# A change to a kernel

A Trainium2 kernel in raw Bass. Each change is traced through the code before it is run; then its result is given, and at the end why.

## The inputs

From the reference program:

~~~python
D_MODEL = 1024
BATCH = 1
SEQ = 1024
DEPTH = 1
DEC_BATCH = 8
DEC_SEQ = 16
PAST_LEN = 256
CHUNK = 64
MIX_WIDTH = D_MODEL
POOL_WIDTH = MIX_WIDTH // 2
POOL_GROUPS = 4
POOL_GROUP_DIM = POOL_WIDTH // POOL_GROUPS
POOL_WINDOWS = (2, 4, 8, 16)
POOL_HIST = max(POOL_WINDOWS) - 1
GMLP_WIDTH = MIX_WIDTH - POOL_WIDTH
GMLP_HEADS = 4
GMLP_HEAD_DIM = GMLP_WIDTH // GMLP_HEADS
GMLP_CHUNK = 128
PEER_HEADS = 8
PEER_NKEYS = 128
PEER_EXPERTS = PEER_NKEYS * PEER_NKEYS
PEER_TOPK = 16
PEER_DKEY = 256
PEER_DHALF = PEER_DKEY // 2
PEER_BLOCK = 256
N_MOD = 6
EPS = 1e-6
kernel_name = "hybrid_pool_gmlp_peer_stream_step"
_drawn_inputs = setup_inputs
def setup_inputs(seed: int = 0) -> dict:
    key = jax.random.key(seed)
    ks = jax.random.split(key, 24)
    f32 = jnp.float32
    nrm = lambda k, shape, s: (jax.random.normal(k, shape, f32) * s).astype(f32)
    D = D_MODEL
    return {
        "x_prompt": nrm(ks[0], (BATCH, SEQ, D), 1.0),
        "x_sample": nrm(ks[1], (DEC_BATCH, DEC_SEQ, D), 1.0),
        "cache_pool": nrm(ks[2], (DEPTH, DEC_BATCH, POOL_HIST, POOL_WIDTH), 1.0),
        "c_prompt": nrm(ks[3], (BATCH, D), 1.0),
        "c_sample": nrm(ks[4], (DEC_BATCH, D), 1.0),
        "w_ada": nrm(ks[5], (DEPTH, D, N_MOD * D), 0.5 * D ** -0.5),
        "b_ada": nrm(ks[6], (DEPTH, N_MOD * D), 0.01),
        "g_norm1": 1.0 + nrm(ks[7], (DEPTH, D), 0.02),
        "w_in": nrm(ks[8], (DEPTH, D, POOL_WIDTH + 2 * GMLP_WIDTH), D ** -0.5),
        "pool_w": nrm(ks[9], (DEPTH, POOL_GROUPS, POOL_GROUP_DIM, POOL_GROUP_DIM), POOL_GROUP_DIM ** -0.5),
        "pool_scale": 1.0 + nrm(ks[10], (DEPTH, POOL_WIDTH), 0.02),
        "gmlp_norm_g": 1.0 + nrm(ks[11], (DEPTH, GMLP_WIDTH), 0.02),
        "gmlp_ws": nrm(ks[12], (DEPTH, GMLP_HEADS, GMLP_CHUNK, GMLP_CHUNK), GMLP_CHUNK ** -0.5),
        "gmlp_bs": nrm(ks[13], (DEPTH, GMLP_HEADS, GMLP_CHUNK), 0.02),
        "w_out": nrm(ks[14], (DEPTH, MIX_WIDTH, D), MIX_WIDTH ** -0.5),
        "g_norm2": 1.0 + nrm(ks[15], (DEPTH, D), 0.02),
        "peer_wq": nrm(ks[16], (DEPTH, D, PEER_HEADS * PEER_DKEY), D ** -0.5),
        "peer_keys": nrm(ks[17], (DEPTH, PEER_HEADS, 2, PEER_NKEYS, PEER_DHALF), PEER_DHALF ** -0.5),
        "peer_u": nrm(ks[18], (DEPTH, PEER_EXPERTS, D), D ** -0.5),
        "peer_v": nrm(ks[19], (DEPTH, PEER_EXPERTS, D), PEER_HEADS ** -0.5),
        "g_final": 1.0 + nrm(ks[20], (D,), 0.02),
    }
def setup_inputs(seed=0):
    import zlib
    import numpy as np
    out = dict(_drawn_inputs(seed))
    spreads = {}
    factors = {'b_ada': 4.083,
     'g_norm1': 2.884,
     'pool_scale': 8.0,
     'gmlp_norm_g': 7.663,
     'gmlp_bs': 22.408,
     'g_norm2': 24.644,
     'g_final': 8.916}
    for name, (base, spread) in spreads.items():
        noise = np.random.default_rng([zlib.crc32(name.encode()), seed]).standard_normal(out[name].shape)
        drawn = base * np.exp(spread * noise) if base else spread * noise
        out[name] = __import__('jax').numpy.asarray(drawn.astype(out[name].dtype))
    for name, factor in factors.items():
        out[name] = (out[name] * factor).astype(out[name].dtype)
    return out
~~~

## The kernel

This version passes the check below. Parts that the changes do not touch are left out, as marked.

~~~python
import concourse.bass as bass
from concourse import mybir
from contextlib import ExitStack
F32 = mybir.dt.float32
F32R = mybir.dt.float32r
BF16 = mybir.dt.bfloat16
U32 = mybir.dt.uint32
ALU = mybir.AluOpType
ACT = mybir.ActivationFunctionType
AX = mybir.AxisListType
P = 128
D = 1024
KD = D // P
HALF = 512
PROMPT_TILES = 8
TILES = 9
STREAMS, STEP = 8, 16
HIST = 15
ZW = 1536
GROUPS = 4
# ... lines 21 to 27 left out
EPS = 1e-6
MODS = 6
SHIFT1, SCALE1, GATE1, SHIFT2, SCALE2, GATE2 = range(MODS)
class Order:
    def __init__(self, eng, sem):
        self.eng, self.sem, self.base, self.n = eng, sem, 0, 0
    def loop(self, base):
        self.base, self.n = base, 0
    def mark(self, ins):
        ins.then_inc(self.sem, 1)
        self.n += 1
    def settle(self):
        self.eng.wait_ge(self.sem, self.base + self.n)
    def then(self, ins):
        self.mark(ins)
        self.settle()
def sems(nc, ctx, stage, names):
    made = {n: ctx.enter_context(nc.semaphore(f"{stage}_{n}")) for n in names.split()}
    return type("Sems", (), made)
def wait(eng, sem, value):
    if not isinstance(value, int) or value > 0:
        eng.wait_ge(sem, value)
def sbuf(nc, ctx, name, shape, dtype=F32):
# ... lines 51 to 58 stand in the diff
        c_rows = sbuf(nc, mem, "c_rows", [NC, D])
        c_silu = sbuf(nc, mem, "c_silu", [NC, D])
        cT = sbuf(nc, mem, "cT", [P, KD, 16])
        ident = sbuf(nc, mem, "ident_a", [P, P])
        selector = sbuf(nc, mem, "selector", [NC, 2, P])
        bias = sbuf(nc, mem, "bias", [NC, MODS * D])
        norm_g = sbuf(nc, mem, "norm_g", [P, 2, D])
        w = [sbuf(nc, mem, f"w_ada{s}", [P, KD, HALF]) for s in range(3)]
        rows = [sbuf(nc, mem, f"mod_row{s}", [NC, HALF]) for s in range(2)]
        spread = sbuf(nc, mem, "mod_spread", [P, 2, MODS, D])
        cT_ps = psum(nc, mem, "cT_ps", [P, KD, 16])
        rows_ps = [psum(nc, mem, f"rows_ps{s}", [NC, HALF]) for s in range(2)]
        spread_ps = [psum(nc, mem, f"spread_ps{s}", [P, 2, HALF]) for s in range(2)]
        w_loaded = [S.w0, S.w1, S.w2]
        w_view = w_ada.rearrange("(k p) n -> p k n", p=P)
        CONSTS = 16 * 5
        block = mem.enter_context(nc.Block())
        @block.sync
        def _(sp):
            sp.dma_start(c_rows[0:1, :], c_prompt).then_inc(S.consts, 16)
            sp.dma_start(c_rows[1:NC, :], c_sample).then_inc(S.consts, 16)
            sp.dma_start(ident[:, :], ident_in).then_inc(S.consts, 16)
            sp.dma_start(selector[:, :, :], selector_in).then_inc(S.consts, 16)
            sp.dma_start(bias[:, :], b_ada.partition_broadcast(NC)).then_inc(S.consts, 16)
            for c in range(CHUNKS):
                if c >= 3:
                    sp.wait_ge(S.rows_ps, c - 2)
                sp.dma_start(w[c % 3][:, :, :], w_view[:, :, c * HALF:(c + 1) * HALF]).then_inc(w_loaded[c % 3], 16)
# ... lines 87 to 92 stand in the diff
            nc.scalar.activation(c_silu[:, :], c_rows[:, :], ACT.Silu).then_inc(S.silu, 1)
            for m in range(MODS):
                act.wait_ge(S.spread, 2 * m + 2)
                act.dma_start(mod_rows[:, m, :, :].rearrange("k p n -> p k n"), spread[:, :, m, :])\
                    .then_inc(S.stored, 16)
            act.wait_ge(S.stored, 16 * MODS)
        @block.vector
        def _(dve):
            dve.wait_ge(S.cT_ps, 1)
            nc.vector.tensor_copy(cT[:, :, 0:NC], cT_ps[:, :, 0:NC]).then_inc(S.cT, 1)
            def finish(c):
                m, half = c // 2, slice(c % 2 * HALF, (c % 2 + 1) * HALF)
                dve.wait_ge(S.spread_ps, c + 1)
                if m in (SCALE1, SCALE2):
                    for kind in range(2):
                        last = nc.vector.scalar_tensor_tensor(
                            out=spread[:, kind, m, half], in0=spread_ps[c % 2][:, kind, :], scalar=1.0,
                            in1=norm_g[:, m // 3, half], op0=ALU.add, op1=ALU.mult)
                else:
                    last = nc.vector.tensor_copy(spread[:, :, m, half], spread_ps[c % 2][:, :, :])
                last.then_inc(S.spread, 1)
# ... lines 114 to 125 left out
        def _(pe):
# ... lines 127 to 132 left out
            def spread_rows(c):
# ... lines 134 to 136 left out
                for kind in range(2):
                    last = nc.tensor.matmul(spread_ps[c % 2][:, kind, :], selector[:, kind, :], rows[c % 2][:, :],
                                            start=True, stop=True)
                last.then_inc(S.spread_ps, 1)
            for c in range(CHUNKS):
                pe.wait_ge(w_loaded[c % 3], (c // 3 + 1) * 16)
                if c >= 2:
                    pe.wait_ge(S.rows, c - 1)
                for k in range(KD):
                    last = nc.tensor.matmul(rows_ps[c % 2][:, :], cT[:, k, 0:NC], w[c % 3][:, k, :],
                                            start=k == 0, stop=k == KD - 1)
                last.then_inc(S.rows_ps, 1)
# ... lines 149 to 164 stand in the diff
        hist = sbuf(nc, mem, "hist", [STREAMS * HIST, HALF])
        pool_w_sb = sbuf(nc, mem, "pool_w_sb", [P, GROUPS, P])
        pool_scale_sb = sbuf(nc, mem, "pool_scale_sb", [P, GROUPS])
        gmlp_g_sb = sbuf(nc, mem, "gmlp_g_sb", [P, HALF])
        ws = sbuf(nc, mem, "ws", [P, 2, GROUPS, P])
        wmT = sbuf(nc, mem, "wmT", [P, 2, GROUPS, P])
# ... lines 171 to 416 stand in the diff
                               "gated_vector gated_pool place_ps placed out0 out1 dve pool")
    HP = HEADS * 2
    WIDE, NARROW = 4, 12
    NW = WIDE * TOPK
    SUMS = NW + NARROW * 4
    with ExitStack() as mem:
        wq_sb = [sbuf(nc, mem, f"wq_sb{b}", [P, KD, HALF]) for b in range(4)]
        keysT = sbuf(nc, mem, "keysT", [P, HP, NKEYS])
        ident = sbuf(nc, mem, "ident_c", [P, P])
        h2T = sbuf(nc, mem, "h2T", [P, KD, P])
        q = sbuf(nc, mem, "q", [P, 4, P])
        qT = sbuf(nc, mem, "qT", [P, HP, P])
# ... lines 429 to 457 left out
        stored = [S.out0, S.out1]
# ... lines 459 to 476 left out
        def periods(eng, choose, place):
            choose(0, True)
            for t in (1,):
                choose(t, True)
                place(t - 1)
            with eng.Fori(2, TILES - 1) as t:
                choose(t, True)
                place(t - 1)
            choose(TILES - 1, False)
            place(TILES - 2)
            place(TILES - 1)
# ... lines 488 to 770 left out
    S = sems(nc, ctx, "exp", "passed consts zero h0 h1 h_split h_used u0 u1 gates vld uT_ps uT_hi uT_lo act_ps gelu "
                             "m m_hi m_lo v_hi v_lo y_ps y_free")
# ... lines 773 to 779 left out
        ident = sbuf(nc, mem, "ident_d", [P, P])
# ... lines 781 to 792 left out
        uT_ps = psum(nc, mem, "uT_ps", [P, KD, P])
# ... lines 794 to 1006 left out
def finishing(nc, ctx, g_final, mod_rows, x1_rows, ff, y_prompt, y_sample):
    S = sems(nc, ctx, "fin", "consts power x0 x1 x_free sumsq mean rstd y0 y1 dve sum")
    with ExitStack() as mem:
        gate2 = sbuf(nc, mem, "gate2", [P, 2, D])
        g = sbuf(nc, mem, "g_final_sb", [P, D])
        power = sbuf(nc, mem, "power_e", [P, 1])
        x1 = [sbuf(nc, mem, f"x1_{s}", [P, D]) for s in range(2)]
        y = [sbuf(nc, mem, f"y{s}", [P, D]) for s in range(2)]
        squares = sbuf(nc, mem, "squares_e", [P, D])
        sumsq = sbuf(nc, mem, "sumsq_e", [P, 1])
        mean = sbuf(nc, mem, "mean_e", [P, 1])
        rstd = sbuf(nc, mem, "rstd_e", [P, 1])
        loaded, stored = [S.x0, S.x1], [S.y0, S.y1]
        block = mem.enter_context(nc.Block())
        def tiles(eng, tile):
            tile(0, 0, 0)
            tile(1, 0, 1)
            with eng.Fori(1, PROMPT_TILES // 2) as i:
                for s in range(2):
                    tile(i * 2 + s, i, s)
            tile(PROMPT_TILES, PROMPT_TILES // 2, 0, sample=True)
# ... lines 1028 to 1031 left out
            def tile(t, i, s, sample=False):
                sp.wait_ge(S.x_free, t + 1)
                sp.dma_start(x1[s][:, :], x1_rows[bass.ds(t, 1), :, :].rearrange("a p d -> p (a d)"))\
                    .then_inc(loaded[s], 16)
# ... lines 1036 to 1041 left out
            def tile(t, i, s, sample=False):
                pool.wait_ge(S.mean, t + 1)
                pool.tensor_tensor(rstd[:, :], mean[:, :], power[:, :], ALU.pow).then_inc(S.rstd, 1)
# ... lines 1045 to 1047 left out
            def tile(t, i, s, sample=False):
                act.wait_ge(S.sum, t + 1)
                nc.scalar.activation(squares[:, :], y[s][:, :], ACT.Square, accum_out=sumsq[:, :]).then_inc(S.sumsq, 1)
                act.wait_ge(S.dve, t * 2 + 2)
                if sample:
                    dst = y_sample.rearrange("b t d -> (b t) d")
                else:
                    dst = y_prompt[0, bass.ds(t * P, P), :]
                act.dma_start(dst, y[s][:, :]).then_inc(stored[s], 16)
# ... lines 1057 to 1060 left out
        def _(dve):
            dve.wait_ge(S.consts, 32)
            def tile(t, i, s, sample=False):
# ... lines 1064 to 1069 left out
                dve.wait_ge(S.sumsq, t + 1)
                nc.vector.tensor_scalar(mean[:, :], sumsq[:, :], 1.0 / D, EPS, ALU.mult, ALU.add).then_inc(S.mean, 1)
                dve.wait_ge(S.sum, t + 1)
                dve.sem_inc(S.x_free, 1)
                dve.wait_ge(S.rstd, t + 1)
                nc.vector.scalar_tensor_tensor(out=y[s][:, :], in0=y[s][:, :], scalar=rstd[:, :], in1=g[:, :],
                                               op0=ALU.mult, op1=ALU.mult).then_inc(S.dve, 1)
            tiles(dve, tile)
def program(nc, a, outs):
    y_prompt, y_sample, pool_prompt_out, pool_sample_out, v_sample_out = outs
    with ExitStack() as ctx:
        mod_rows = nc.dram_tensor("mod_rows", (2, MODS, P, D), F32, kind="Internal").ap()
# ... lines 1082 to 1093 stand in the diff
            finishing(nc, ctx, a["g_final"], mod_rows, x1_rows, ff, y_prompt, y_sample)
_INS = ['x_prompt', 'x_sample', 'cache_pool', 'c_prompt', 'c_sample', 'w_ada', 'b_ada', 'g_norm1', 'w_in', 'pool_w',
        'pool_scale', 'gmlp_norm_g', 'gmlp_ws', 'gmlp_bs', 'w_out', 'g_norm2', 'peer_wq', 'peer_keys', 'peer_u',
        'peer_v', 'g_final']
_OUTS = [(1, 1024, 1024), (8, 16, 1024), (1, 1, 15, 512), (1, 8, 15, 512), (1, 8, 16, 512)]
def _constants():
    import numpy as np
    selector = np.zeros((1 + STREAMS, 2, P), np.float32)
    selector[0, 0, :] = 1
    for t in range(P):
        selector[1 + t // STEP, 1, t] = 1
    bands = np.zeros((P, 5, GROUPS, P), np.float32)
# ... lines 1106 to 1121 left out
def kernel(**inputs):
# ... lines 1123 to 1132 left out
    outs = [nc.dram_tensor(f"out_{i}", shape, F32, kind="ExternalOutput").ap() for i, shape in enumerate(_OUTS)]
# ... lines 1134 to 1136 left out
~~~

## The check

Each version is built for the chip and then run in the instruction-level simulator with its race detector on. The run must end, and the outputs must be finite and agree with the reference within bounds. A version can fail by a data race, a semaphore race, a deadlock, NaN or inf, wrong values, a read of memory that it has not written, or a refusal by the build. The simulator fills memory that was never written with NaN and refuses most reads of bytes that still belong to an earlier tile.

## Change 1, to the kernel above

~~~diff
--- before.py
+++ after.py
@@ -51,8 +51,8 @@
     return ctx.enter_context(nc.sbuf_tensor(name, shape, dtype))
 def psum(nc, ctx, name, shape, dtype=F32):
     return ctx.enter_context(nc.psum_tensor(name, shape, dtype))
-def modulation(nc, ctx, c_prompt, c_sample, w_ada, b_ada, g1, g2, selector_in, ident_in, mod_rows):
-    S = sems(nc, ctx, "mod", "consts silu cT_ps cT w0 w1 w2 rows_ps rows spread_ps spread norm_g stored")
+def modulation(nc, ctx, c_prompt, c_sample, w_ada, b_ada, g1, g2, selector_in, ident_in, w_in, w_in_sb, mod_rows):
+    S = sems(nc, ctx, "mod", "consts silu cT_ps cT w0 w1 w2 rows_ps rows spread_ps spread norm_g stored w_in")
     NC = 1 + STREAMS
     CHUNKS = MODS * D // HALF
     with ExitStack() as mem:
@@ -87,6 +87,10 @@
                 if c == 0:
                     sp.dma_start(norm_g[:, 0, :], g1.partition_broadcast(P)).then_inc(S.norm_g, 16)
                     sp.dma_start(norm_g[:, 1, :], g2.partition_broadcast(P)).then_inc(S.norm_g, 16)
+                if c >= CHUNKS - KD:
+                    k = c - (CHUNKS - KD)
+                    sp.dma_start(w_in_sb[:, k, :], w_in[k * P:(k + 1) * P, :]).then_inc(S.w_in, 16)
+            sp.wait_ge(S.w_in, 16 * KD)
         @block.scalar
         def _(act):
             act.wait_ge(S.consts, CONSTS)
@@ -149,16 +153,28 @@
                 if c:
                     spread_rows(c - 1)
             spread_rows(CHUNKS - 1)
-def mixing(nc, ctx, x_prompt, x_sample, cache_pool, w_in, pool_w, pool_scale, gmlp_g, gmlp_ws, gmlp_bs,
+class Tile:
+    def __init__(self, j, offset=0):
+        self.j, self.offset = j, offset
+        self.n = j * 2 + offset
+        self.half = j + offset // 2
+        self.s = offset % 2
+        known = isinstance(j, int)
+        self.first = known and self.n == 0
+        self.last = self.sample = known and self.n == TILES - 1
+    def after(self, k):
+        return Tile(self.j, self.offset + k)
+def mixing(nc, ctx, x_prompt, x_sample, cache_pool, w_in_sb, pool_w, pool_scale, gmlp_g, gmlp_ws, gmlp_bs,
            w_out, ident_in, bands_in, mod_rows, x1_rows, h2T_tiles, pool_prompt_out, pool_sample_out, v_sample_out):
-    S = sems(nc, ctx, "mix", "passed consts x0 x1 ws_ps ws_sb wm mods sumsq mean rstd h hT_ps hT z_ps zp zu zv "
-                             "vmean vrstd vn gmlp_ps diff diffT pool mixT mix h2T_ps h2T x1_out h2T_out "
-                             "x1_ready outs zero dve")
-    x_loaded = [S.x0, S.x1]
+    S = sems(nc, ctx, "mix", "passed consts early mods_in mods_sample w_out_in x0 x1 r0 r1 ws_ps ws_sb wm bs_rep zero "
+                             "sumsq mean rstd h_scaled h hT_ps hT z_ps zp zu zv v_squared v_summed vmean vrstd "
+                             "v_scaled vn diff diffT pool pool_mixed gmlp_ps s_biased gmlp_mixed mix mix_read "
+                             "x1_ready sumsq2 mean2 rstd2 h2_scaled h2 h2T_ps h2T x1_out0 x1_out1 h2T_out outs")
+    x_loaded, r_loaded = [S.x0, S.x1], [S.r0, S.r1]
+    x1_stored = [S.x1_out0, S.x1_out1]
     with ExitStack() as mem:
-        w_in_sb = sbuf(nc, mem, "w_in_sb", [P, KD, ZW])
         w_out_sb = sbuf(nc, mem, "w_out_sb", [P, KD, D])
-        mods = sbuf(nc, mem, "mods", [P, 5, D])
+        mods = sbuf(nc, mem, "mods", [P, 2, 5, D])
         ident = sbuf(nc, mem, "ident_b", [P, P])
         bands = sbuf(nc, mem, "bands", [P, 5, GROUPS, P])
         BAND_FIRST, BAND_NEXT, BAND_SAMPLE, BAND_BEFORE, BAND_HIST = range(5)
@@ -171,246 +187,398 @@
         bs = sbuf(nc, mem, "bs", [P, 2, GROUPS, P])
         power = sbuf(nc, mem, "power", [P, GROUPS])
         x = [sbuf(nc, mem, f"x_in{s}", [P, D]) for s in range(2)]
-        squares = sbuf(nc, mem, "squares", [P, D])
+        squares = sbuf(nc, mem, "squares", [P, D], BF16)
+        squares2 = sbuf(nc, mem, "squares2", [P, D], BF16)
         sumsq = sbuf(nc, mem, "sumsq", [P, 1])
         mean = sbuf(nc, mem, "mean", [P, 1])
         rstd = sbuf(nc, mem, "rstd", [P, 1])
+        sumsq2 = sbuf(nc, mem, "sumsq2", [P, 1])
+        mean2 = sbuf(nc, mem, "mean2", [P, 1])
+        rstd2 = sbuf(nc, mem, "rstd2", [P, 1])
         h = sbuf(nc, mem, "h", [P, D])
         hT = sbuf(nc, mem, "hT", [P, KD, P])
         p = [sbuf(nc, mem, f"p{s}", [P, HALF]) for s in range(2)]
-        u = sbuf(nc, mem, "u", [P, HALF])
+        uT = sbuf(nc, mem, "uT", [P, GROUPS, P])
         v = sbuf(nc, mem, "v", [P, GROUPS, P])
         vsq = sbuf(nc, mem, "vsq", [P, GROUPS, P])
         vsum = sbuf(nc, mem, "vsum", [P, GROUPS])
         vrstd = sbuf(nc, mem, "vrstd", [P, GROUPS])
+        sT = sbuf(nc, mem, "sT", [P, GROUPS, P])
         diffT = sbuf(nc, mem, "diffT", [P, GROUPS, P])
         mixT = sbuf(nc, mem, "mixT", [P, KD, P])
-        x1 = sbuf(nc, mem, "x1", [P, D])
+        x1 = [sbuf(nc, mem, f"x1_in{s}", [P, D]) for s in range(2)]
+        gated = sbuf(nc, mem, "gated_mix", [P, D])
+        h2 = sbuf(nc, mem, "h2", [P, D])
+        h2T = sbuf(nc, mem, "h2T_b", [P, KD, P])
         t_ps = psum(nc, mem, "t_ps", [P, KD, P])
         z_ps = psum(nc, mem, "z_ps", [P, 3, HALF])
         mix_ps = psum(nc, mem, "mix_ps", [P, 2, HALF])
-        uT_ps, sT_ps = t_ps[:, 0:4, :], t_ps[:, 4:8, :]
-        diff_ps = mix_ps[:, 0, :].rearrange("p (g t) -> p g t", g=GROUPS)
+        diff_ps = psum(nc, mem, "diff_ps", [P, GROUPS, P])
+        sT_ps = mix_ps[:, 0, :].rearrange("p (g t) -> p g t", g=GROUPS)
         pool_ps = mix_ps[:, 1, :].rearrange("p (g t) -> p g t", g=GROUPS)
-        CONSTS = 16 * 19
+        EARLY = 16 * (2 + STREAMS)
+        CONSTS = 16 * 6
         block = mem.enter_context(nc.Block())
-        def tiles(eng, tile):
-            tile(0, 0, 0)
-            tile(1, 0, 1)
-            with eng.Fori(1, PROMPT_TILES // 2) as i:
-                for s in range(2):
-                    tile(i * 2 + s, i, s)
-            tile(PROMPT_TILES, PROMPT_TILES // 2, 0, sample=True)
+        def periods(eng, period):
+            period(Tile(0, 0))
+            period(Tile(0, 1))
+            with eng.Fori(1, 3) as j:
+                period(Tile(j, 0))
+                period(Tile(j, 1))
+            for t in range(6, TILES):
+                period(Tile(3, t - 6))
         @block.sync
         def _(sp):
-            c = S.consts
-            sp.dma_start(w_in_sb[:, :, :], w_in.rearrange("(k p) n -> p k n", p=P)).then_inc(c, 16)
-            sp.dma_start(w_out_sb[:, :, :], w_out.rearrange("(k p) n -> p k n", p=P)).then_inc(c, 16)
-            sp.dma_start(ident[:, :], ident_in).then_inc(c, 16)
-            sp.dma_start(bands[:, :, :, :], bands_in).then_inc(c, 16)
-            sp.dma_start(hist[:, :], cache_pool.rearrange("l b r c -> (l b r) c")).then_inc(c, 16)
-            sp.dma_start(pool_w_sb[:, :, :], pool_w.rearrange("g c d -> c g d")).then_inc(c, 16)
-            sp.dma_start(pool_scale_sb[:, :], pool_scale.rearrange("(g c) -> c g", g=GROUPS),
-                         allow_slow_non_contiguous=True).then_inc(c, 16)
-            sp.dma_start(gmlp_g_sb[:, :], gmlp_g.partition_broadcast(P)).then_inc(c, 16)
-            sp.dma_start(ws[:, 0, :, :], gmlp_ws.rearrange("h i j -> i h j")).then_inc(c, 16)
+            def src(t):
+                if t.sample:
+                    return x_sample.rearrange("b t d -> (b t) d")
+                return x_prompt[0, bass.ds(t.n * P, P), :]
+            def load_x(t):
+                wait(sp, S.h, t.n - 1)
+                sp.dma_start(x[t.s][:, :], src(t)).then_inc(x_loaded[t.s], 16)
+            def load_residual(t):
+                wait(sp, x1_stored[t.s], t.half * 16)
+                sp.dma_start(x1[t.s][:, :], src(t)).then_inc(r_loaded[t.s], 16)
+            sp.dma_start(x[0][:, :], src(Tile(0))).then_inc(x_loaded[0], 16)
+            sp.dma_start(mods[:, 0, 0:2, :], mod_rows[0, 0:2, :, :].rearrange("m p n -> p m n"))\
+                .then_inc(S.mods_in, 16)
+            sp.dma_start(ident[:, :], ident_in).then_inc(S.early, 16)
+            sp.dma_start(ws[:, 0, :, :], gmlp_ws.rearrange("h i j -> i h j")).then_inc(S.early, 16)
             sp.wait_ge(S.zero, 1)
             for b in range(STREAMS):
                 span = slice(b * STEP, (b + 1) * STEP)
                 sp.dma_start(ws[span, 1, :, span], gmlp_ws[:, 0:STEP, 0:STEP].rearrange("h i j -> i h j"))\
-                    .then_inc(c, 16)
+                    .then_inc(S.early, 16)
+            sp.dma_start(x[1][:, :], src(Tile(0, 1))).then_inc(x_loaded[1], 16)
+            c = S.consts
             sp.dma_start(bs[:, 0, :, :].rearrange("p h i -> p (h i)"),
                          gmlp_bs.rearrange("h i -> (h i)").partition_broadcast(P)).then_inc(c, 16)
-            sp.dma_start(mods[:, :, :], mod_rows[0, 0:5, :, :].rearrange("m p n -> p m n")).then_inc(c, 16)
-            def tile(t, i, s, sample=False):
-                if not sample:
-                    src = x_prompt[0, bass.ds(t * P, P), :]
-                else:
-                    src = x_sample.rearrange("b t d -> (b t) d")
-                if not (isinstance(t, int) and t < 2):
-                    sp.wait_ge(S.x1_ready, t - 1)
-                sp.dma_start(x[s][:, :], src).then_inc(x_loaded[s], 16)
-            tiles(sp, tile)
-            sp.wait_ge(S.h2T_ps, TILES - 1)
-            sp.dma_start(mods[:, :, :], mod_rows[1, 0:5, :, :].rearrange("m p n -> p m n")).then_inc(S.mods, 16)
+            sp.dma_start(gmlp_g_sb[:, :], gmlp_g.partition_broadcast(P)).then_inc(c, 16)
+            sp.dma_start(pool_w_sb[:, :, :], pool_w.rearrange("g c d -> c g d")).then_inc(c, 16)
+            sp.dma_start(pool_scale_sb[:, :], pool_scale.rearrange("(g c) -> c g", g=GROUPS),
+                         allow_slow_non_contiguous=True).then_inc(c, 16)
+            sp.dma_start(bands[:, :, :, :], bands_in).then_inc(c, 16)
+            sp.dma_start(hist[:, :], cache_pool.rearrange("l b r c -> (l b r) c")).then_inc(c, 16)
+            sp.dma_start(w_out_sb[:, :, :], w_out.rearrange("(k p) n -> p k n", p=P)).then_inc(S.w_out_in, 16)
+            sp.dma_start(mods[:, 0, 2:5, :], mod_rows[0, 2:5, :, :].rearrange("m p n -> p m n"))\
+                .then_inc(S.w_out_in, 16)
+            sp.dma_start(x1[0][:, :], src(Tile(0))).then_inc(r_loaded[0], 16)
+            sp.dma_start(x1[1][:, :], src(Tile(0, 1))).then_inc(r_loaded[1], 16)
+            sp.dma_start(mods[:, 1, :, :], mod_rows[1, 0:5, :, :].rearrange("m p n -> p m n"))\
+                .then_inc(S.mods_sample, 16)
+            def period(t):
+                if not (t.last or t.after(1).last):
+                    load_x(t.after(2))
+                if not (t.first or t.last):
+                    load_residual(t.after(1))
+            periods(sp, period)
         @block.gpsimd
         def _(pool):
             pool.memset(ws[:, 1, :, :], 0.0).then_inc(S.zero, 1)
             pool.memset(power[:, :], -0.5).then_inc(S.zero, 1)
+            pool.wait_ge(S.zero, 2)
+            def root(t):
+                pool.wait_ge(S.mean, t.n + 1)
+                pool.tensor_tensor(rstd[:, :], mean[:, :], power[:, 0:1], ALU.pow).then_inc(S.rstd, 1)
+            def head_roots(t):
+                pool.wait_ge(S.vmean, t.n + 1)
+                pool.tensor_tensor(vrstd[:, :], vsum[:, :], power[:, :], ALU.pow).then_inc(S.vrstd, 1)
+            def store_x1(t):
+                pool.wait_ge(S.h2, t.n + 1)
+                pool.sem_inc(S.passed, 1)
+                pool.dma_start(x1_rows[bass.ds(t.n, 1), :, :].rearrange("a p d -> p (a d)"), x1[t.s][:, :])\
+                    .then_inc(x1_stored[t.s], 16)
+            def root_x1(t):
+                pool.wait_ge(S.mean2, t.n + 1)
+                pool.tensor_tensor(rstd2[:, :], mean2[:, :], power[:, 0:1], ALU.pow).then_inc(S.rstd2, 1)
+            def store_h2T(t):
+                pool.wait_ge(S.h2T, t.n * 2 + 2)
+                pool.sem_inc(S.passed, 1)
+                pool.dma_start(h2T_tiles[bass.ds(t.n, 1), :, :].rearrange("a p d -> p (a d)"),
+                               h2T[:, :, :].rearrange("p k t -> p (k t)")).then_inc(S.h2T_out, 16)
+            def period(t):
+                if not t.first:
+                    root_x1(t.after(-1))
+                if not (t.last or t.after(1).last):
+                    root(t.after(2))
+                if not t.first:
+                    store_x1(t.after(-1))
+                    store_h2T(t.after(-1))
+                if not t.last:
+                    head_roots(t.after(1))
+            root(Tile(0))
             pool.wait_ge(S.ws_sb, 2)
             pool.affine_select(out=wmT[:, :, :, :], in_=wmT[:, :, :, :], compare_op=ALU.is_ge, fill=0.0, base=0,
                                pattern=[[0, 2 * GROUPS], [1, P]], channel_multiplier=-1).then_inc(S.wm, 1)
-            pool.wait_ge(S.zero, 2)
-            def tile(t, i, s, sample=False):
-                pool.wait_ge(S.mean, t * 2 + 1)
-                pool.tensor_tensor(rstd[:, :], mean[:, :], power[:, 0:1], ALU.pow).then_inc(S.rstd, 1)
-                pool.wait_ge(S.vmean, t + 1)
-                pool.tensor_tensor(vrstd[:, :], vsum[:, :], power[:, :], ALU.pow).then_inc(S.vrstd, 1)
-                pool.wait_ge(S.zp, t + 1)
-                if sample:
-                    for b in range(STREAMS):
-                        pool.dma_start(pool_sample_out[0, b, :, :], p[0][b * STEP + 1:(b + 1) * STEP, :])\
-                            .then_inc(S.outs, 16)
-                    pool.wait_ge(S.vn, t + 1)
-                    pool.dma_start(v_sample_out.rearrange("l b t c -> (l b t) c"),
-                                   v[:, :, :].rearrange("p g c -> p (g c)")).then_inc(S.outs, 16)
-                pool.wait_ge(S.mean, t * 2 + 2)
-                pool.tensor_tensor(rstd[:, :], mean[:, :], power[:, 0:1], ALU.pow).then_inc(S.rstd, 1)
-                pool.wait_ge(S.x1_ready, t + 1)
-                pool.sem_inc(S.passed, 1)
-                pool.dma_start(x1_rows[bass.ds(t, 1), :, :].rearrange("a p d -> p (a d)"), x1[:, :])\
-                    .then_inc(S.x1_out, 16)
-                pool.wait_ge(S.h2T, t * 2 + 2)
-                pool.sem_inc(S.passed, 1)
-                pool.dma_start(h2T_tiles[bass.ds(t, 1), :, :].rearrange("a p d -> p (a d)"),
-                               hT[:, :, :].rearrange("p k t -> p (k t)")).then_inc(S.h2T_out, 16)
-            tiles(pool, tile)
-            pool.wait_ge(S.x1_out, 16 * TILES)
+            root(Tile(0, 1))
+            head_roots(Tile(0))
+            periods(pool, period)
+            root_x1(Tile(0, TILES - 1))
+            store_x1(Tile(0, TILES - 1))
+            pool.wait_ge(S.zp, TILES)
+            for b in range(STREAMS):
+                pool.dma_start(pool_sample_out[0, b, :, :], p[0][b * STEP + 1:(b + 1) * STEP, :]).then_inc(S.outs, 16)
+            pool.wait_ge(S.vn, TILES)
+            pool.dma_start(v_sample_out.rearrange("l b t c -> (l b t) c"),
+                           v[:, :, :].rearrange("p g c -> p (g c)")).then_inc(S.outs, 16)
+            pool.dma_start(pool_prompt_out[0, 0, :, :], p[1][P - HIST:P, :]).then_inc(S.outs, 16)
+            store_h2T(Tile(0, TILES - 1))
+            pool.wait_ge(S.x1_out0, 16 * 5)
+            pool.wait_ge(S.x1_out1, 16 * 4)
             pool.wait_ge(S.h2T_out, 16 * TILES)
-            pool.dma_start(pool_prompt_out[0, 0, :, :], p[1][P - HIST:P, :]).then_inc(S.outs, 16)
             pool.wait_ge(S.outs, 16 * (STREAMS + 2))
         @block.scalar
         def _(act):
-            def tile(t, i, s, sample=False):
-                act.wait_ge(x_loaded[s], (i + 1) * 16)
-                wait(act, S.mean, t * 2)
-                nc.scalar.activation(squares[:, :], x[s][:, :], ACT.Square, accum_out=sumsq[:, :]).then_inc(S.sumsq, 1)
-                act.wait_ge(S.hT_ps, t + 1)
-                wait(act, S.h2T_out, t * 16)
+            def square_x(t):
+                act.wait_ge(x_loaded[t.s], (t.half + 1) * 16)
+                wait(act, S.mean, t.n)
+                nc.scalar.activation(squares[:, :], x[t.s][:, :], ACT.Square, accum_out=sumsq[:, :])\
+                    .then_inc(S.sumsq, 1)
+            def square_x1(t):
+                act.wait_ge(S.x1_ready, t.n + 1)
+                wait(act, S.mean2, t.n)
+                nc.scalar.activation(squares2[:, :], x1[t.s][:, :], ACT.Square, accum_out=sumsq2[:, :])\
+                    .then_inc(S.sumsq2, 1)
+            def copy_hT(t):
+                act.wait_ge(S.hT_ps, t.n + 1)
+                wait(act, S.z_ps, t.n * 3)
                 for half in (slice(0, 4), slice(4, 8)):
                     nc.scalar.activation(hT[:, half, :], t_ps[:, half, :], ACT.Copy).then_inc(S.hT, 1)
-                act.wait_ge(S.z_ps, t * 3 + 1)
-                nc.scalar.activation(p[s][:, :], z_ps[:, 0, :], ACT.Copy).then_inc(S.zp, 1)
-                act.wait_ge(S.z_ps, t * 3 + 2)
-                nc.scalar.activation(u[:, :], z_ps[:, 1, :], ACT.Gelu).then_inc(S.zu, 1)
-                act.wait_ge(S.z_ps, t * 3 + 3)
+            def copy_h2T(t):
+                act.wait_ge(S.h2T_ps, t.n + 1)
+                wait(act, S.h2T_out, t.n * 16)
+                for half in (slice(0, 4), slice(4, 8)):
+                    nc.scalar.activation(h2T[:, half, :], t_ps[:, half, :], ACT.Copy).then_inc(S.h2T, 1)
+            def take_p(t):
+                act.wait_ge(S.z_ps, t.n * 3 + 1)
+                nc.scalar.activation(p[t.s][:, :], z_ps[:, 0, :], ACT.Copy).then_inc(S.zp, 1)
+            def take_u(t):
+                act.wait_ge(S.z_ps, t.n * 3 + 2)
+                wait(act, S.gmlp_mixed, t.n)
+                nc.scalar.activation(uT[:, :, :].rearrange("p g t -> p (g t)"), z_ps[:, 1, :], ACT.Gelu)\
+                    .then_inc(S.zu, 1)
+            def take_v(t):
+                act.wait_ge(S.z_ps, t.n * 3 + 3)
                 nc.scalar.activation(v[:, :, :].rearrange("p g c -> p (g c)"), z_ps[:, 2, :], ACT.Gelu)\
                     .then_inc(S.zv, 1)
-                act.wait_ge(S.diff, t + 1)
-                nc.scalar.activation(diffT[:, :, :], diff_ps, ACT.Copy).then_inc(S.diffT, 1)
-                act.wait_ge(S.x1_ready, t + 1)
-                nc.scalar.activation(squares[:, :], x1[:, :], ACT.Square, accum_out=sumsq[:, :]).then_inc(S.sumsq, 1)
-                act.wait_ge(S.h2T_ps, t + 1)
-                for half in (slice(0, 4), slice(4, 8)):
-                    nc.scalar.activation(hT[:, half, :], t_ps[:, half, :], ACT.Copy).then_inc(S.h2T, 1)
-            tiles(act, tile)
+            def period(t):
+                if not t.last:
+                    copy_hT(t.after(1))
+                if not t.first:
+                    square_x1(t.after(-1))
+                act.wait_ge(S.diff, t.n + 1)
+                nc.scalar.activation(diffT[:, :, :], diff_ps[:, :, :], ACT.Copy).then_inc(S.diffT, 1)
+                if not (t.last or t.after(1).last):
+                    square_x(t.after(2))
+                if not t.last:
+                    take_p(t.after(1))
+                    take_u(t.after(1))
+                if not t.first:
+                    copy_h2T(t.after(-1))
+                if not t.last:
+                    take_v(t.after(1))
+            square_x(Tile(0))
+            copy_hT(Tile(0))
+            square_x(Tile(0, 1))
+            take_p(Tile(0))
+            take_u(Tile(0))
+            take_v(Tile(0))
+            periods(act, period)
+            square_x1(Tile(0, TILES - 1))
+            copy_h2T(Tile(0, TILES - 1))
         @block.vector
         def _(dve):
-            own = Order(dve, S.dve)
-            FIRST, PER_TILE = 2, 7
-            dve.wait_ge(S.consts, CONSTS)
-            dve.wait_ge(S.ws_ps, 1)
-            nc.vector.tensor_copy(wmT[:, 0, :, :], t_ps[:, 0:4, :]).then_inc(S.ws_sb, 1)
-            nc.vector.tensor_copy(wmT[:, 1, :, :], t_ps[:, 4:8, :]).then_inc(S.ws_sb, 1)
-            own.mark(nc.vector.tensor_copy(
-                bs[:, 1, :, :].rearrange("p h (b i) -> p h b i", b=STREAMS),
-                bs[:, 0, :, 0:STEP].rearrange("p h (b i) -> p h b i", b=1)
-                .to_broadcast([P, GROUPS, STREAMS, STEP])))
-            own.then(nc.vector.memset(vsq[:, :, :], 0.0))
-            def tile(t, i, s, sample=False):
-                kind = int(sample)
-                own.loop(FIRST + t * PER_TILE)
-                def normed(src, shift, scale, n):
-                    dve.wait_ge(S.sumsq, t * 2 + n)
-                    nc.vector.tensor_scalar(mean[:, :], sumsq[:, :], 1.0 / D, EPS, ALU.mult, ALU.add)\
-                        .then_inc(S.mean, 1)
-                    dve.wait_ge(S.rstd, t * 2 + n)
-                    own.then(nc.vector.scalar_tensor_tensor(out=h[:, :], in0=src, scalar=rstd[:, :],
-                                                            in1=mods[:, scale, :], op0=ALU.mult, op1=ALU.mult))
-                    nc.vector.tensor_tensor(h[:, :], h[:, :], mods[:, shift, :], ALU.add).then_inc(S.h, 1)
-                if sample:
-                    dve.wait_ge(S.mods, 16)
-                wait(dve, S.h2T_ps, t)
-                normed(x[s][:, :], SHIFT1, SCALE1, 1)
-                dve.wait_ge(S.zv, t + 1)
-                own.then(nc.vector.tensor_tensor(vsq[:, :, :], v[:, :, :], v[:, :, :], ALU.mult))
-                own.then(nc.vector.tensor_reduce(vsum[:, :], vsq[:, :, :], AX.X, ALU.add))
-                nc.vector.tensor_scalar(vsum[:, :], vsum[:, :], 1.0 / P, EPS, ALU.mult, ALU.add)\
-                    .then_inc(S.vmean, 1)
-                dve.wait_ge(S.vrstd, t + 1)
-                own.then(nc.vector.tensor_tensor(v[:, :, :], v[:, :, :],
-                                                 vrstd[:, :].rearrange("p (g c) -> p g c", c=1)
-                                                 .to_broadcast([P, GROUPS, P]), ALU.mult))
+            def norm_x(t):
+                kind = int(t.sample)
+                dve.wait_ge(S.sumsq, t.n + 1)
+                nc.vector.tensor_scalar(mean[:, :], sumsq[:, :], 1.0 / D, EPS, ALU.mult, ALU.add).then_inc(S.mean, 1)
+                dve.wait_ge(S.rstd, t.n + 1)
+                wait(dve, S.hT_ps, t.n)
+                nc.vector.scalar_tensor_tensor(out=h[:, :], in0=x[t.s][:, :], scalar=rstd[:, :],
+                                               in1=mods[:, kind, SCALE1, :], op0=ALU.mult, op1=ALU.mult)\
+                    .then_inc(S.h_scaled, 1)
+                dve.wait_ge(S.h_scaled, t.n + 1)
+                nc.vector.tensor_tensor(h[:, :], h[:, :], mods[:, kind, SHIFT1, :], ALU.add).then_inc(S.h, 1)
+            def mean_x1(t):
+                dve.wait_ge(S.sumsq2, t.n + 1)
+                nc.vector.tensor_scalar(mean2[:, :], sumsq2[:, :], 1.0 / D, EPS, ALU.mult, ALU.add)\
+                    .then_inc(S.mean2, 1)
+            def norm_x1(t):
+                kind = int(t.sample)
+                dve.wait_ge(S.rstd2, t.n + 1)
+                wait(dve, S.h2T_ps, t.n)
+                nc.vector.scalar_tensor_tensor(out=h2[:, :], in0=x1[t.s][:, :], scalar=rstd2[:, :],
+                                               in1=mods[:, kind, SCALE2, :], op0=ALU.mult, op1=ALU.mult)\
+                    .then_inc(S.h2_scaled, 1)
+                dve.wait_ge(S.h2_scaled, t.n + 1)
+                nc.vector.tensor_tensor(h2[:, :], h2[:, :], mods[:, kind, SHIFT2, :], ALU.add).then_inc(S.h2, 1)
+            def norm_v(t):
+                dve.wait_ge(S.zv, t.n + 1)
+                nc.vector.tensor_tensor(vsq[:, :, :], v[:, :, :], v[:, :, :], ALU.mult).then_inc(S.v_squared, 1)
+                dve.wait_ge(S.v_squared, t.n + 1)
+                nc.vector.tensor_reduce(vsum[:, :], vsq[:, :, :], AX.X, ALU.add).then_inc(S.v_summed, 1)
+                dve.wait_ge(S.v_summed, t.n + 1)
+                nc.vector.tensor_scalar(vsum[:, :], vsum[:, :], 1.0 / P, EPS, ALU.mult, ALU.add).then_inc(S.vmean, 1)
+                dve.wait_ge(S.vrstd, t.n + 1)
+                nc.vector.tensor_tensor(v[:, :, :], v[:, :, :], vrstd[:, :].rearrange("p (g c) -> p g c", c=1)
+                                        .to_broadcast([P, GROUPS, P]), ALU.mult).then_inc(S.v_scaled, 1)
+                dve.wait_ge(S.v_scaled, t.n + 1)
                 nc.vector.tensor_tensor(v[:, :, :], v[:, :, :],
                                         gmlp_g_sb[:, :].rearrange("p (g c) -> p g c", g=GROUPS), ALU.mult)\
                     .then_inc(S.vn, 1)
-                dve.wait_ge(S.gmlp_ps, t + 1)
-                own.then(nc.vector.tensor_tensor(vsq[:, :, :], sT_ps, bs[:, kind, :, :], ALU.add))
-                nc.vector.tensor_tensor(mixT[:, 4:8, :], uT_ps, vsq[:, :, :], ALU.mult).then_inc(S.mixT, 1)
-                dve.wait_ge(S.pool, t + 1)
-                nc.vector.tensor_tensor(mixT[:, 0:4, :], pool_ps,
-                                        pool_scale_sb[:, :].rearrange("p (g c) -> p g c", c=1)
-                                        .to_broadcast([P, GROUPS, P]), ALU.mult).then_inc(S.mixT, 1)
-                dve.wait_ge(S.mix, t + 1)
-                wait(dve, S.x1_out, t * 16)
-                own.then(nc.vector.tensor_tensor(x1[:, :], mix_ps[:, :, :].rearrange("p a n -> p (a n)"),
-                                                 mods[:, GATE1, :], ALU.mult))
-                nc.vector.tensor_tensor(x1[:, :], x1[:, :], x[s][:, :], ALU.add).then_inc(S.x1_ready, 1)
-                dve.wait_ge(S.x1_ready, t + 1)
-                normed(x1[:, :], SHIFT2, SCALE2, 2)
-                assert own.n == PER_TILE, own.n
-            tiles(dve, tile)
+            def mix_gmlp(t):
+                dve.wait_ge(S.gmlp_ps, t.n + 1)
+                nc.vector.tensor_tensor(sT[:, :, :], sT_ps, bs[:, int(t.sample), :, :], ALU.add)\
+                    .then_inc(S.s_biased, 1)
+                dve.wait_ge(S.s_biased, t.n + 1)
+                dve.wait_ge(S.zu, t.n + 1)
+                nc.vector.tensor_tensor(mixT[:, 4:8, :], uT[:, :, :], sT[:, :, :], ALU.mult).then_inc(S.gmlp_mixed, 1)
+            def mix_pool(t):
+                dve.wait_ge(S.pool, t.n + 1)
+                nc.vector.tensor_tensor(mixT[:, 0:4, :], pool_ps, pool_scale_sb[:, :]
+                                        .rearrange("p (g c) -> p g c", c=1).to_broadcast([P, GROUPS, P]), ALU.mult)\
+                    .then_inc(S.pool_mixed, 1)
+            def add_mix(t):
+                dve.wait_ge(S.mix, t.n + 1)
+                nc.vector.tensor_tensor(gated[:, :], mix_ps[:, :, :].rearrange("p a n -> p (a n)"),
+                                        mods[:, int(t.sample), GATE1, :], ALU.mult).then_inc(S.mix_read, 1)
+                dve.wait_ge(S.mix_read, t.n + 1)
+                dve.wait_ge(r_loaded[t.s], (t.half + 1) * 16)
+                nc.vector.tensor_tensor(x1[t.s][:, :], x1[t.s][:, :], gated[:, :], ALU.add).then_inc(S.x1_ready, 1)
+            def period(t):
+                if not t.first:
+                    add_mix(t.after(-1))
+                mix_gmlp(t)
+                if not t.first:
+                    mean_x1(t.after(-1))
+                mix_pool(t)
+                if not t.first:
+                    norm_x1(t.after(-1))
+                if not (t.last or t.after(1).last):
+                    norm_x(t.after(2))
+                if not t.last:
+                    norm_v(t.after(1))
+            dve.wait_ge(S.mods_in, 16)
+            norm_x(Tile(0))
+            dve.wait_ge(S.ws_ps, 1)
+            nc.vector.tensor_copy(wmT[:, 0, :, :], z_ps[:, 0, :].rearrange("p (g t) -> p g t", g=GROUPS))\
+                .then_inc(S.ws_sb, 1)
+            nc.vector.tensor_copy(wmT[:, 1, :, :], z_ps[:, 1, :].rearrange("p (g t) -> p g t", g=GROUPS))\
+                .then_inc(S.ws_sb, 1)
+            norm_x(Tile(0, 1))
+            dve.wait_ge(S.consts, CONSTS)
+            nc.vector.tensor_copy(bs[:, 1, :, :].rearrange("p h (b i) -> p h b i", b=STREAMS),
+                                  bs[:, 0, :, 0:STEP].rearrange("p h (b i) -> p h b i", b=1)
+                                  .to_broadcast([P, GROUPS, STREAMS, STEP])).then_inc(S.bs_rep, 1)
+            norm_v(Tile(0))
+            dve.wait_ge(S.bs_rep, 1)
+            dve.wait_ge(S.w_out_in, 32)
+            dve.wait_ge(S.mods_sample, 16)
+            periods(dve, period)
+            add_mix(Tile(0, TILES - 1))
+            mean_x1(Tile(0, TILES - 1))
+            norm_x1(Tile(0, TILES - 1))
         @block.tensor
         def _(pe):
-            pe.wait_ge(S.consts, CONSTS)
-            for kind in range(2):
-                for g in range(GROUPS):
-                    last = nc.tensor.transpose(t_ps[:, kind * 4 + g, :], ws[:, kind, g, :], ident[:, :])
-            last.then_inc(S.ws_ps, 1)
-            pe.wait_ge(S.wm, 1)
-            def tile(t, i, s, sample=False):
-                pe.wait_ge(S.h, t * 2 + 1)
-                wait(pe, S.h2T, t * 2)
+            def transpose_h(t):
+                pe.wait_ge(S.h, t.n + 1)
+                if not (isinstance(t.n, int) and t.n < 3):
+                    pe.wait_ge(S.h2T, (t.n - 2) * 2)
                 for k in range(KD):
                     last = nc.tensor.transpose(t_ps[:, k, :], h[:, k * P:(k + 1) * P], ident[:, :])
                 last.then_inc(S.hT_ps, 1)
-                pe.wait_ge(S.hT, t * 2 + 2)
-                for b in range(3):
-                    for k in range(KD):
+            def project(t, b):
+                if b == 0:
+                    pe.wait_ge(S.hT, t.n * 2 + 2)
+                wait(pe, (S.zp, S.zu, S.zv)[b], t.n)
+                for k in range(KD):
+                    if b != 1:
                         last = nc.tensor.matmul(z_ps[:, b, :], hT[:, k, :], w_in_sb[:, k, b * HALF:(b + 1) * HALF],
                                                 start=k == 0, stop=k == KD - 1)
-                    last.then_inc(S.z_ps, 1)
-                pe.wait_ge(S.zp, t + 1)
-                now = BAND_SAMPLE if sample else BAND_NEXT
-                before = bands[:, BAND_BEFORE]
-                rows = p[1 - s]
-                if sample:
-                    before, rows = bands[0:STREAMS * HIST, BAND_HIST], hist
-                first = isinstance(t, int) and t == 0
-                if first:
+                if b == 1:
+                    for g in range(GROUPS):
+                        chan = slice(HALF + g * P, HALF + (g + 1) * P)
+                        for k in range(KD):
+                            last = nc.tensor.matmul(z_ps[:, 1, g * P:(g + 1) * P], w_in_sb[:, k, chan], hT[:, k, :],
+                                                    start=k == 0, stop=k == KD - 1)
+                last.then_inc(S.z_ps, 1)
+            def difference(t):
+                pe.wait_ge(S.zp, t.n + 1)
+                wait(pe, S.diffT, t.n)
+                now, before, rows = BAND_NEXT, bands[:, BAND_BEFORE], p[1 - t.s]
+                if t.sample:
+                    now, before, rows = BAND_SAMPLE, bands[0:STREAMS * HIST, BAND_HIST], hist
+                if t.first:
                     now = BAND_FIRST
                 for g in range(GROUPS):
                     chan = slice(g * P, (g + 1) * P)
-                    last = nc.tensor.matmul(diff_ps[:, g, :], p[s][:, chan], bands[:, now, g, :],
-                                            start=True, stop=first)
-                    if not first:
+                    last = nc.tensor.matmul(diff_ps[:, g, :], p[t.s][:, chan], bands[:, now, g, :],
+                                            start=True, stop=t.first)
+                    if not t.first:
                         last = nc.tensor.matmul(diff_ps[:, g, :], rows[:, chan], before[:, g, :],
                                                 start=False, stop=True)
                 last.then_inc(S.diff, 1)
-                pe.wait_ge(S.zu, t + 1)
+            def mix_tokens(t):
+                pe.wait_ge(S.vn, t.n + 1)
+                wait(pe, S.mix_read, t.n)
                 for g in range(GROUPS):
-                    nc.tensor.transpose(uT_ps[:, g, :], u[:, g * P:(g + 1) * P], ident[:, :])
-                pe.wait_ge(S.diffT, t + 1)
+                    last = nc.tensor.matmul(sT_ps[:, g, :], v[:, g, :], wmT[:, int(t.sample), g, :],
+                                            start=True, stop=True)
+                last.then_inc(S.gmlp_ps, 1)
+            def mix_channels(t):
+                pe.wait_ge(S.diffT, t.n + 1)
                 for g in range(GROUPS):
                     last = nc.tensor.matmul(pool_ps[:, g, :], pool_w_sb[:, g, :], diffT[:, g, :],
                                             start=True, stop=True)
                 last.then_inc(S.pool, 1)
-                pe.wait_ge(S.vn, t + 1)
-                for g in range(GROUPS):
-                    last = nc.tensor.matmul(sT_ps[:, g, :], v[:, g, :], wmT[:, int(sample), g, :],
-                                            start=True, stop=True)
-                last.then_inc(S.gmlp_ps, 1)
-                pe.wait_ge(S.mixT, t * 2 + 2)
+            def transpose_h2(t):
+                pe.wait_ge(S.h2, t.n + 1)
+                if t.last or t.after(1).last:
+                    pe.wait_ge(S.hT, TILES * 2)
+                else:
+                    pe.wait_ge(S.hT, (t.n + 3) * 2)
+                if t.last:
+                    pe.wait_ge(S.h2T, t.n * 2)
+                for k in range(KD):
+                    last = nc.tensor.transpose(t_ps[:, k, :], h2[:, k * P:(k + 1) * P], ident[:, :])
+                last.then_inc(S.h2T_ps, 1)
+            def project_out(t):
+                pe.wait_ge(S.gmlp_mixed, t.n + 1)
+                pe.wait_ge(S.pool_mixed, t.n + 1)
                 for b in range(2):
                     for k in range(KD):
                         last = nc.tensor.matmul(mix_ps[:, b, :], mixT[:, k, :], w_out_sb[:, k, b * HALF:(b + 1) * HALF],
                                                 start=k == 0, stop=k == KD - 1)
                 last.then_inc(S.mix, 1)
-                pe.wait_ge(S.h, t * 2 + 2)
-                for k in range(KD):
-                    last = nc.tensor.transpose(t_ps[:, k, :], h[:, k * P:(k + 1) * P], ident[:, :])
-                last.then_inc(S.h2T_ps, 1)
-            tiles(pe, tile)
+            def period(t):
+                if not t.last:
+                    transpose_h(t.after(1))
+                difference(t)
+                mix_tokens(t)
+                if not t.last:
+                    project(t.after(1), 0)
+                mix_channels(t)
+                if not t.last:
+                    project(t.after(1), 1)
+                if not t.first:
+                    transpose_h2(t.after(-1))
+                if not t.last:
+                    project(t.after(1), 2)
+                project_out(t)
+            pe.wait_ge(S.early, EARLY)
+            for kind in range(2):
+                for g in range(GROUPS):
+                    last = nc.tensor.transpose(z_ps[:, kind, g * P:(g + 1) * P], ws[:, kind, g, :], ident[:, :])
+            last.then_inc(S.ws_ps, 1)
+            transpose_h(Tile(0))
+            pe.wait_ge(S.ws_sb, 2)
+            for b in range(3):
+                project(Tile(0), b)
+            pe.wait_ge(S.wm, 1)
+            pe.wait_ge(S.consts, CONSTS)
+            pe.wait_ge(S.w_out_in, 32)
+            periods(pe, period)
+            transpose_h2(Tile(0, TILES - 1))
 def routing(nc, ctx, wq, keys, ident_in, h2T_tiles, gate_blocks):
     S = sems(nc, ctx, "route", "passed consts wq0 wq1 wq2 wq3 iota h2 keys_ps keysT q_ps q qT_ps qT scores "
                                "scores_used shifted exp gate_ready ranked keyed slotsT_ps slotsT left right_hot "
@@ -1082,12 +1250,13 @@
         x1_rows = nc.dram_tensor("x1_rows", (TILES, P, D), F32, kind="Internal").ap()
         h2T_tiles = nc.dram_tensor("h2T_tiles", (TILES, P, D), F32, kind="Internal").ap()
         gate_blocks = nc.dram_tensor("gate_blocks", (BLOCKS, P, NKEYS, BLOCK), F32, kind="Internal").ap()
-        modulation(nc, ctx, a["c_prompt"], a["c_sample"], a["w_ada"][0], a["b_ada"][0], a["g_norm1"][0],
-                   a["g_norm2"][0], a["selector"], a["identity"], mod_rows)
-        mixing(nc, ctx, a["x_prompt"], a["x_sample"], a["cache_pool"], a["w_in"][0], a["pool_w"][0],
-               a["pool_scale"][0], a["gmlp_norm_g"][0], a["gmlp_ws"][0], a["gmlp_bs"][0], a["w_out"][0],
-               a["identity"], a["bands"], mod_rows, x1_rows, h2T_tiles, pool_prompt_out, pool_sample_out,
-               v_sample_out)
+        with nc.sbuf_tensor("w_in_sb", [P, KD, ZW], F32) as w_in_sb:
+            modulation(nc, ctx, a["c_prompt"], a["c_sample"], a["w_ada"][0], a["b_ada"][0], a["g_norm1"][0],
+                       a["g_norm2"][0], a["selector"], a["identity"], a["w_in"][0], w_in_sb, mod_rows)
+            mixing(nc, ctx, a["x_prompt"], a["x_sample"], a["cache_pool"], w_in_sb, a["pool_w"][0],
+                   a["pool_scale"][0], a["gmlp_norm_g"][0], a["gmlp_ws"][0], a["gmlp_bs"][0], a["w_out"][0],
+                   a["identity"], a["bands"], mod_rows, x1_rows, h2T_tiles, pool_prompt_out, pool_sample_out,
+                   v_sample_out)
         routing(nc, ctx, a["peer_wq"][0], a["peer_keys"][0], a["identity"], h2T_tiles, gate_blocks)
         with nc.sbuf_tensor("ff", [P, TILES, D], F32) as ff:
             experts(nc, ctx, a["peer_u"][0], a["peer_v"][0], a["identity"], h2T_tiles, gate_blocks, ff)
~~~

### Trace

1. Inventory.
 - `modulation`: takes `w_in`, `w_in_sb`. SP issues 8 row-block loads at c = 4..11 and waits `S.w_in` at 128.
 - `Tile`: index arithmetic for `n`, `half`, `s`.
 - `mixing` semaphores and buffers: `w_in_sb` moves out; `mods` doubles; `squares2`, `uT`, `sT`, two `x1`, `gated`, `h2`, `h2T` and `diff_ps` are new.
 - SP, Pool, ACT, DVE and PE streams become a software pipeline over periods 0..8.
 - `program`: `w_in_sb` is allocated around both stages.

2. Space.
 - SBUF bytes per partition in `mixing`: w_in 49152, w_out 32768, mods 40960, ident 512, bands 10240, hist 2048, pool_w 2048, gmlp_g 2048, ws/wmT/bs 12288, x 8192, squares pair 4096, h/hT/p 12288, uT/v/vsq 6144, sT/diffT 4096, mixT 4096, x1 8192, gated/h2/h2T 12288, small ones 88. Sum: 211544.
 - The Trainium skill gives 224 KiB less 16 KiB of scratch, about 212992. The margin is 1448 bytes; rounding the ten small tensors up to 32 bytes costs about 230, so it fits narrowly.
 - `modulation`: 145408 + 49152 = 194560, which fits.
 - PSUM banks: `t_ps` 2, `z_ps` 3, `mix_ps` 2, `diff_ps` 1, exactly 8.

3. Is `w_in_sb` written before PE reads it? `w_in_sb[:, k, :]` takes rows k*128..k*128+127 for k = 0..7. `sp.wait_ge(S.w_in, 16 * KD)` waits the full 128 inside the earlier block, and only the total is waited, so sharing the semaphore is harmless.

4. Indices. Periods run n = 0, 1, then j = 1, 2 giving 2..5, then `Tile(3, 0..2)` giving 6, 7, 8. `after(-1)` at offset 0 gives half j-1, s 1. `after(2)` inside the loop reaches at most tile 7. `Tile(0, 8)` has half 4, s 0, sample true. Correct.

5. Start-up counts.
 - `EARLY` = 160 = ident + ws + 8 blocks. `CONSTS` = 96 = six loads. `w_out_in` = 32 = two.
 - PE transposes `ws` into `z_ps` banks 0 and 1; DVE copies them and raises `ws_sb` to 2; PE waits 2 before `project(Tile(0), 0)`.
 - DVE does `norm_x(0)` before waiting `ws_ps`; PE produces `ws_ps` without DVE. Pool does `root(0)`, then waits `ws_sb`, then `root(1)`, matching DVE order. No cycle.

6. Loads. `load_x(t)` waits `S.h >= n-1`: tile 2 needs h = 1, after both reads of tile 0's `x[0]`. Tile 8 needs 7. `load_residual(2)` waits `x1_out0 >= 16`, the store of tile 0, which itself waited `S.h2 >= 1`. Tile 8 waits 64: stores of tiles 0, 2, 4, 6. Closed.

7. Is `t_ps` always emptied before reuse? PE order: hT0, hT1, [hT2, h2T0], [hT3, h2T1], ..., [hT8, h2T6], h2T7, h2T8.
 - `transpose_h(n)`, n >= 3, waits `h2T >= (n-2)*2`, the copy of tile n-3: right. For n = 1, 2 the earlier `project` waited `hT` at 2 and 4.
 - `transpose_h2(n)` waits `hT >= (n+3)*2`, copies through tile n+2: right. n = 6 and 7 wait 18.
 - n = 8 also waits `h2T >= 16`. But n = 7 follows h2T6 with no `h2T >= 14`. Does anything close that? `transpose_h2(7)` waits `h2 >= 8`; that needs `rstd2`, `mean2` and so `sumsq2 >= 8`, raised by ACT's `square_x1(7)` in period 8. ACT issued `copy_h2T(6)` in period 7, with `take_v(8)` between. The Trainium skill calls ACT's queue strict FIFO; it does not state completion order for ACT in those words. A second chain goes through `zv` 9, `vn` 9 and `mix_tokens(8)`, also raised by an ACT instruction after the copies. The kernel already counts on this in-order completion on DVE, in `finish`, where only the last of two instructions increments. The gap closes through ACT order.

8. `z_ps` and `hT`. `project(t, b)` waits `zp`, `zu` or `zv` at n, the reader of the previous tile's bank. `copy_hT(t)` waits `z_ps >= 3n`. For b = 1, `start` clears bits bank-wide per group, but each group's eight steps finish before the next starts, so sums stand. The operand swap yields channels on partitions and tokens on columns, matching `uT[p, g, t]` and `mixT[4:8]`.

9. `mix_ps`. `mix_tokens(t)` waits `mix_read >= t`, which covers bank 0 and, by PE order, `mix_channels(t)` in bank 1. `project_out(t)` waits both `gmlp_mixed` and `pool_mixed`. `mixT` is overwritten in period t only after `add_mix(t-1)` waited `mix >= t`. `diff_ps` is guarded by `diffT >= n`.

10. `p`, `v`, `uT`. `take_p(t+1)` overwrites tile t-1's `p`; it waits `z_ps >= 3(t+1)+1`, and PE issues that project after `difference(t)`; the skill states that matmuls complete in program order. `take_v(t+1)` likewise follows `mix_tokens(t)`. `take_u(t+1)` waits `gmlp_mixed >= t+1`.

11. Statistics. `sumsq` reuse waits `mean >= n`; `mean` reuse follows DVE's wait on `rstd`; `rstd` reuse follows `h_scaled`. The second norm has the same links with `mean2`, `rstd2`, `h2_scaled`, and `h2` waits `h2T_ps >= n`. Each DVE read of its own fresh result has a wait, as the skill demands. The removed `vsq` memset matters little: `norm_v` writes all of `vsq` first. `squares` in BF16 is never read, and `accum_out` stays fp32.

12. Deadlock, middle period t = 4. DVE: add_mix(3) (mix 4), mix_gmlp(4), mean_x1(3), mix_pool(4), norm_x1(3), norm_x(6), norm_v(5). PE: transpose_h(5), difference(4), mix_tokens(4) (mix_read 4), project(5,0), channels(4), project(5,1), transpose_h2(3) (h2 4), project(5,2), project_out(4). ACT needs x1_ready 4 before diffT(4), and gmlp_mixed 5 before copy_h2T(3). Pool: root_x1(3), root(6), stores, head_roots(5). Each wait points to something earlier; SP's residual for 5 needs only the store of 3. No cycle.

13. Ending. ACT, DVE and PE each finish tile 8; Pool runs root_x1(8) and store_x1(8), then 10 `outs` DMAs, waiting 160. `p[1]` still holds tile 7. `x1_out0` 80 and `x1_out1` 64 match 5 and 4 stores.

14. Weighing. No fault met. The riskiest new access is `transpose_h2(7)` into `t_ps`, closed through `square_x1`'s wait chain and ACT order; next is the narrow SBUF sum. The forecast is a pass.

Verdict before the run: it passes the check (chance of passing: 77 in 100).

### Result

The version passed the check.

## Why change 1 passed

A near version failed with a semaphore race:

~~~text
SemaphoreRace: SP (I-392) increments semaphore 117:mix_mods_in from 16 to 32 and is not ordered after DVE (I-798)'s wait for it >= 16, which can be met by SP (I-369) (incremented it to 16) and also by this update: on hardware the wait may pass after either.
~~~

From that version to this one (the hunks that bear on the fault; 5 others are left out):

~~~diff
--- before.py
+++ after.py
@@ -167,9 +167,10 @@
 def mixing(nc, ctx, x_prompt, x_sample, cache_pool, w_in_sb, pool_w, pool_scale, gmlp_g, gmlp_ws, gmlp_bs,
            w_out, ident_in, bands_in, mod_rows, x1_rows, h2T_tiles, pool_prompt_out, pool_sample_out, v_sample_out):
-    S = sems(nc, ctx, "mix", "passed consts early mods_in w_out_in x0 x1 r0 r1 ws_ps ws_sb wm bs_rep zero "
+    S = sems(nc, ctx, "mix", "passed consts early mods_in mods_sample w_out_in x0 x1 r0 r1 ws_ps ws_sb wm bs_rep zero "
                              "sumsq mean rstd h_scaled h hT_ps hT z_ps zp zu zv v_squared v_summed vmean vrstd "
                              "v_scaled vn diff diffT pool pool_mixed gmlp_ps s_biased gmlp_mixed mix mix_read "
-                             "x1_ready sumsq2 mean2 rstd2 h2_scaled h2 h2T_ps h2T x1_out h2T_out outs")
+                             "x1_ready sumsq2 mean2 rstd2 h2_scaled h2 h2T_ps h2T x1_out0 x1_out1 h2T_out outs")
     x_loaded, r_loaded = [S.x0, S.x1], [S.r0, S.r1]
+    x1_stored = [S.x1_out0, S.x1_out1]
     with ExitStack() as mem:
         w_out_sb = sbuf(nc, mem, "w_out_sb", [P, KD, D])
@@ -266,5 +266,5 @@
             sp.dma_start(x1[1][:, :], src(Tile(0, 1))).then_inc(r_loaded[1], 16)
             sp.dma_start(mods[:, 1, :, :], mod_rows[1, 0:5, :, :].rearrange("m p n -> p m n"))\
-                .then_inc(S.mods_in, 16)
+                .then_inc(S.mods_sample, 16)
             def period(t):
                 if not (t.last or t.after(1).last):
@@ -472,5 +474,5 @@
             dve.wait_ge(S.bs_rep, 1)
             dve.wait_ge(S.w_out_in, 32)
-            dve.wait_ge(S.mods_in, 32)
+            dve.wait_ge(S.mods_sample, 16)
             periods(dve, period)
             add_mix(Tile(0, TILES - 1))
~~~

The easiest place to break was the `mods` loads. SP issues `mods[:, 0, 0:2, :]` early so that `norm_x(Tile(0))` can start, and later issues `mods[:, 1, :, :]`. No SP wait depends on DVE between the two, since `sp.wait_ge(S.zero, 1)` is met by Pool.

In the near version both loads raised `S.mods_in`, and DVE waited for 16, then for 32. The message names the pair: SP (I-392) takes the semaphore from 16 to 32, unordered after the wait by DVE (I-798) for 16, which SP (I-369) is meant to meet.

The rule comes from the message, and the DMA page gives the chip's reason: the engines of one DMA post their +1s separately, only the full 16 means that all its data landed, and completion is not FIFO per issuing engine. Two loads in flight can therefore fill the count of 16 before the first has landed, and `norm_x` would read stale `mods`. That harm on a chip was not run.

Here `.then_inc(S.mods_sample, 16)` gives the second load its own semaphore, and `dve.wait_ge(S.mods_sample, 16)` replaces the wait for 32. The printed hunks also split `x1_out` into `S.x1_out0` and `S.x1_out1`; the message does not name that semaphore. `S.mods_in` has one increment of 16 and one wait for 16. `S.early`, `S.consts` and `S.w_out_in` do take several DMAs, but each is waited only at its total: 160, 96 and 32.

The trace in hindsight. Steps 6 to 13 carried the forecast by matching buffer reuse, wait cycles and final counts.

The decisive point was missed. Step 5 counts `EARLY`, `CONSTS` and `w_out_in`, and step 3 notes for `w_in` that "only the total is waited". Neither applies that test to `S.mods_in` and `S.mods_sample`, the pair whose sharing failed in the near version. Partial counts are also waited on `x_loaded`, `r_loaded`, `x1_stored` and `S.h2T_out`, but there each later DMA is held until the wait for the earlier count has passed.

The pass settles the narrow space sum of step 2 (211544 bytes recounted) for the build. It settles for the checker the `transpose_h2(7)` doubt of step 7. Whether ACT order alone suffices there on a chip was not run.

To carry over. When a change splits one up-front load into early and late DMAs with a consumer wait for each, check that no wait for a partial count can also be met by a later DMA on the same semaphore. Either order the later DMA after that wait or after the increments that the wait counts, or give it its own semaphore.
